# A change to a kernel

A Trainium2 kernel in raw Bass. Each change is traced through the code before it is run; then its result is given, and at the end why.

## The inputs

From the reference program:

~~~python
D_MODEL = 1024
BATCH = 1
SEQ = 512
DEPTH = 1
CTX_LEN = 256
GRID_W = 64
D_MIX = D_MODEL
D_ATTN = D_MIX // 2
D_CONV = D_MIX - D_ATTN
HEAD_DIM = 64
N_Q_HEADS = D_ATTN // HEAD_DIM
N_KV_HEADS = 2
GROUP = N_Q_HEADS // N_KV_HEADS
ROPE_AXIS_DIM = HEAD_DIM // 2
ROPE_THETA = 10000.0
Q_BLOCK = 128
CONV_WIDTH = 31
CONV_PAD = (CONV_WIDTH - 1) // 2
EPS = 1e-6
Q_LO, Q_HI = 0, D_ATTN
K_LO, K_HI = Q_HI, Q_HI + N_KV_HEADS * HEAD_DIM
V_LO, V_HI = K_HI, K_HI + N_KV_HEADS * HEAD_DIM
ZA_LO, ZA_HI = V_HI, V_HI + D_ATTN
GLU_LO, GLU_HI = ZA_HI, ZA_HI + 2 * D_CONV
ZC_LO, ZC_HI = GLU_HI, GLU_HI + D_CONV
D_IN = ZC_HI
N_MIXERS = 2
MIX_WIDTH = 3 * D_MODEL // 4
MEM_WIDTH = D_MODEL - MIX_WIDTH
MEM_HEADS = 4
MEM_HEAD_DIM = MEM_WIDTH // MEM_HEADS
MEM_TOKENS = 256
RWKV_HEADS = MIX_WIDTH // HEAD_DIM
DECAY_LORA = 64
ICLR_LORA = 64
GATE_LORA = 128
RWKV_COLS = 3 * MIX_WIDTH + DECAY_LORA + ICLR_LORA + GATE_LORA
RWKV_IN = RWKV_COLS + MEM_WIDTH
D_FF = 4 * D_MODEL
def setup_inputs(seed=0):
    out = dict(first_inputs(seed))
    for name, value in second_inputs(seed + 1).items():
        if name != "x":
            out[name + "_2"] = value
    return out
def setup_inputs(seed=0):
    import zlib
    import numpy as np
    out = dict(_drawn_inputs(seed))
    spreads = {}
    factors = {'ctx': 3.117,
     'b_mod': 2.964,
     'q_norm_w': 8.0,
     'k_norm_w': 8.0,
     'conv_b': 7.034,
     'conv_ln_w': 3.613,
     'conv_ln_b': 8.0,
     'b_pw': 5.864,
     'mem_norm_g_2': 8.0,
     'mem_q_norm_g_2': 8.0,
     'mem_k_norm_g_2': 8.0,
     'rw_w2_2': 4.837,
     'rw_a0_2': 3.578,
     'rw_k_k_2': 11.239,
     'rw_lnx_g_2': 11.696,
     'rw_lnx_b_2': 55.264,
     'norm_ffn_g_2': 3.637,
     'rw_r_k_2': 3.107}
    for name, (base, spread) in spreads.items():
        noise = np.random.default_rng([zlib.crc32(name.encode()), seed]).standard_normal(out[name].shape)
        drawn = base * np.exp(spread * noise) if base else spread * noise
        out[name] = jnp.asarray(drawn.astype(out[name].dtype))
    for name, factor in factors.items():
        out[name] = (out[name] * factor).astype(out[name].dtype)
    return out
~~~

## The kernel

This version passes the check below. Parts that the changes do not touch are left out, as marked.

~~~python
from contextlib import ExitStack
import numpy as np
import concourse.bass as bass
from concourse import mybir
F32 = mybir.dt.float32
F32R = mybir.dt.float32r
ALU = mybir.AluOpType
ACT = mybir.ActivationFunctionType
AX = mybir.AxisListType.X
P = 128
D = 1024
DK = D // P
# ... lines 13 to 23 left out
NP = 6
C = 64
NC = S // C
G = 4
PARITIES = 2
HEADS = 2
LEVELS = (2, 4, 8, 16, 32)
# ... lines 31 to 46 left out
MU_CHAIN = 2 * len(LEVELS)
ROTATE_7 = -1
TURN_LAG, VALUE_LAG = 2, 3
PROBS, TURNED = 2 * VALUE_LAG, 4
# ... lines 51 to 69 left out
TAB = [("cos", S), ("sin", S), ("reset", S), ("rot", P), ("heads", P), ("ones", P), ("ident", P),
       ("eye", C), ("before", C), ("upto", C), ("m1", C), ("m1t", C)] + [(f"m{b}", C) for b in LEVELS]
# ... lines 72 to 77 left out
BLOCKS = (["kmem0", "kmem1"]
# ... lines 79 to 88 left out
BLOCK_AT = {n: i for i, n in enumerate(BLOCKS)}
# ... lines 90 to 92 left out
SPLIT_AT = {n: i for i, n in enumerate(SPLIT)}
# ... lines 94 to 97 left out
BEFORE = [max((a for a in range(b) if SLOT[a] == SLOT[b]), default=None) for b in range(len(BLOCKS))]
OUT_ORDER = (4, 5, 6, 7, 0, 1, 2, 3)
CAT_ORDER = (0, 1, 2, 3, 4, 6, 7, 5)
BESIDE_CHAIN = [[("k", 2, 4)], [("k", 4, 6)], [("k", 6, DK)], [("r", 0, 2)], [("r", 2, 5)], [("r", 5, DK)]]
CHAIN = range(1, NC - 1)
assert len(BESIDE_CHAIN) == len(CHAIN) and MU_CHAIN + len(CHAIN) + 4 == MUNITS + MAHEAD + 1
def beside_chain(p, x):
    return f"{x}_{p + 2}" if p + 2 < NP else {"k": "qm0", "r": "qm1"}[x]
def beside_level(p, b):
    last = {LEVELS[0]: ["gm"], LEVELS[1]: ["gv"], LEVELS[3]: ["gg"]}.get(b, []) if p else []
    following = {LEVELS[1]: ["v"], LEVELS[3]: ["bon"]}.get(b, []) if p + 1 < NP else []
    return [f"{x}_{p - 1}" for x in last] + [f"{x}_{p + 1}" for x in following]
QZ_BLOCKS = [f"q{j}" for j in range(NQ)] + [f"zc{i}" for i in range(CK)] + [f"za{j}" for j in range(NQ)]
def psum_order():
    o = [(n, 1, None) for n in ("mem_sum", "ctx_sum", "kmem0", "kmem1", "hs0", "hs1")]
    rotation = [None]
    def add(*names):
        o.extend((n, 1, rotation[0]) for n in names)
    add("shift_lo", "shift_hi", "x_sum", "scale_lo", "scale_hi", "shift_t", "scale_t", "vmem")
    for i in range(CK):
        add(f"a{i}", f"g{i}")
    add("kx", "kc", "hs2", "rot0", "hs3", "vx", "v_lo")
    for n, x in enumerate(QZ_BLOCKS):
        add(x)
        if n == 0:
            add("v_hi")
        elif n <= NQ:
            add(f"hs{3 + n}", f"rot{n}")
    add("gate_lo", "gate_hi")
    for u in range(STEPS + VALUE_LAG):
        if u < STEPS:
            for h in range(2):
                o.append((f"s{u}_{h}", 2, 2 * h))
        t, v = u - TURN_LAG, u - VALUE_LAG
        for h in range(2):
            if 0 <= t < STEPS:
                for x in range(2):
                    o.append((f"pt{t}_{h}_{x}", 1, 4 + x))
            if h == 0 and v >= 0 and v % QT == 0:
                o.append((f"o{v // QT}", 1, 6))
        if u in BESIDE_ATTENTION:
            o.append((BESIDE_ATTENTION[u], 1, 7))
    add(*(f"out{m}" for m in range(DK)), "h1_sum", "wdad", "gd")
    side = [0]
    def aside(*names):
        for n in names:
            o.append((n, 1, side_banks[0][side[0] % len(side_banks[0])]))
            side[0] += 1
    side_banks = [(4, 5)]
    def memory_unit(i):
        if i < MUNITS:
            aside(f"e{i}")
        if 0 <= i - MAHEAD < MUNITS:
            aside(f"et{i - MAHEAD}")
        v = i - MAHEAD - 1
        if v >= 0 and v % 8 == 0:
            o.append((f"mo{v // 8}", 1, 7))
    add(*(f"{x}_0" for x in "kwArv"), "kks_0", "bon_0", *(f"{x}_1" for x in "wAkr"), "kks_1")
    for p in range(NP):
# ... lines 157 to 163 stand in the diff
            o.extend((f"y{b}_{p}_{h}", 1, first + h) for h in range(HEADS))
            aside(*beside_level(p, b))
            if final:
                memory_unit(2 * n)
            if b == LEVELS[2]:
                aside(f"mv_{p}")
            if b != LEVELS[-1]:
                o.extend((f"x{b}_{p}_{h}", 2, (first + 2 * h + 2) % 4) for h in range(HEADS))
            else:
                o.extend((f"xf_{p}_{h}", 1, 2 + h) for h in range(HEADS))
            if final:
                memory_unit(2 * n + 1)
        o.extend((f"wu_{p}_{h}", 1, h) for h in range(HEADS))
        if p + 2 < NP:
            aside(f"w_{p + 2}", f"A_{p + 2}")
        if not final:
            aside(beside_chain(p, "k"))
        o.append((f"gr_{p}", 2, 2))
        o.append((f"f_{p}", 2, 0))
        o.append((f"yu_{p}", 2, 4 if final else 6))
        if final:
            side_banks[0] = (6, 3)
        for n in CHAIN:
            o.append((f"h_{p}_{n}", 1, n % 2))
            if n == CHAIN[0]:
                o.append((f"yh_{p}", 1, 2))
            if n == G and p == NP - 2:
                aside("hs8")
            aside(*(beside_chain(p, x) for x, lo, hi in BESIDE_CHAIN[n - 1] if lo == 0 and not final))
            if final:
                memory_unit(MU_CHAIN + n - 1)
        if p + 2 < NP:
            aside(f"kks_{p + 2}")
        elif not final:
            aside("hs9")
    for n, x in enumerate(("gm", "gv", "gg")):
        memory_unit(MU_CHAIN + len(CHAIN) + n)
        o.append((f"{x}_{NP - 1}", 1, n % 2))
    memory_unit(MU_CHAIN + len(CHAIN) + 3)
    rotation[0] = None
    add(*(f"mix{m}" for m in range(DK)), "h2_sum")
    for h in range(HALVES):
        add(*(f"up{m}" for m in range(h * FH_TILES, (h + 1) * FH_TILES)), *(f"down{h}_{m}" for m in range(DK)))
    return o
def tiles(name):
    kind = name.split("_")[0]
    if kind in ("nf", "na", "ka", "gr", "f", "yu") or kind.startswith("x") and kind[1:].isdigit():
        return 4
    if kind in ("xf", "mv", "wu", "h", "yh") and name.count("_") >= 1 or kind.startswith("y") and kind[1:].isdigit():
        return 2
    return 2 if kind.startswith("o") and kind[1:].isdigit() else 1
def psum_plan():
    last, fulls, frees, at, plan = [None] * 8, [0] * 8, [0] * 8, 0, {}
    for name, n, pinned in psum_order():
        here = at % 8 if pinned is None else at % 8 % 7 if pinned == ROTATE_7 else pinned
        fulls[here] += tiles(name)
        frees[here] += 1
        before = []
        for b in range(here, here + n):
            if last[b] is not None and last[b] not in before:
                before.append(last[b])
            last[b] = name
        assert name not in plan, name
        plan[name] = (here, n, fulls[here], frees[here], before)
# ... lines 228 to 235 left out
def build(nc, small, tables, xT, ctxT, memT, weights, saved, outT):
    plan = psum_plan()
    with ExitStack() as ctx:
# ... lines 239 to 300 left out
        B = [region(at + i * S, NC, C) for i in range(2)]; at += 2 * S
        KD = [region(at + i * S, NC, C) for i in range(2)]; at += 2 * S
        AR = [region(at, 2, NC, C)]; at += 2 * S
        AV, KKN = region(at, S), region(at + S, S); at += 2 * S
        AR.append(region(at, 2, NC, C)); at += 2 * S
# ... lines 306 to 308 left out
        H = region(at, NC, C); at += S
        BV = [BV0, TB[:, TAT["cos"][0]:TAT["cos"][0] + S]]
        half = at
        TM, TAM, WU = (region(half + i * 2 * S, G, HEADS, 2 * C) for i in range(3))
# ... lines 313 to 315 left out
        NT, Y, TK, TV, MAK, MRK = (region(at + i * S, NC, C) for i in range(6)); at += 6 * S
        GT, RP, FB = (region(at + i * S, NC, C) for i in range(3)); at += 3 * S
        def heads_first(x):
            return x.rearrange("p (h c) t -> p h c t", h=HEADS)
        def pairs_first(x):
            return x.rearrange("p (c h) t -> p c h t", h=HEADS)
        XT, XN = (heads_first(XX[:, i, :].rearrange("p (n t) -> p n t", t=C)) for i in range(2))
        NT, Y, MAK, MRK = map(heads_first, (NT, Y, MAK, MRK))
        TK, TV = map(pairs_first, (TK, TV))
# ... lines 325 to 354 left out
        def mask(name, *times):
            m = tab(name)
            for _ in times:
                m = m[:, None]
            return m.to_broadcast([P, *times, C])
        def rows(half):
            return slice(half * DH, (half + 1) * DH)
        def by_head(name):
            return bank(name).rearrange("p (h c k t) -> p h c k t", h=HEADS, c=G, k=2)
        def flipped(name):
            return bank(name).rearrange("p (h k c t) -> p h k c t", h=HEADS, k=2, c=G)
# ... lines 366 to 415 left out
        def is_full(name):
            return full[plan[name][0]], plan[name][2]
# ... lines 418 to 432 left out
        def free_inc(ins, name):
            ins.then_inc(free[plan[name][0]], 1)
# ... lines 435 to 441 left out
        for n, (name, frees, _) in enumerate(sigmoids):
# ... lines 443 to 447 left out
        head_at = {name: n for n, (name, _) in enumerate(heads)}
        block = ctx.enter_context(nc.Block())
        @block.sync
        def _(sp):
# ... lines 452 to 456 left out
            for b, name in enumerate(BLOCKS):
# ... lines 458 to 469 left out
                if BEFORE[b] is not None:
                    before = last_product(BLOCKS[BEFORE[b]])
                    if before in SPLIT_AT and BLOCKS[BEFORE[b]] not in ("k", "v"):
                        sp.wait_ge(w_low, SPLIT_AT[before] + 1)
                    elif before is None:
                        mod_seen += 1
                        sp.wait_ge(mod_block_used, mod_seen)
                    else:
                        sp.wait_ge(*is_full(before))
# ... lines 479 to 496 left out
        def _(pe):
            order = iter(psum_order())
            def take(name, w=None, rows=slice(0, P)):
                assert next(order)[0] == name, name
                for before in plan[name][4]:
                    pe.wait_ge(*is_free(before))
# ... lines 503 to 522 left out
            def split_product(block_name, out, high, low, order=range(DK), first=True, last=True, each=None):
# ... lines 524 to 526 left out
                for n, k in enumerate(order):
# ... lines 528 to 607 left out
            for n, x in enumerate(QZ_BLOCKS):
# ... lines 609 to 615 left out
                elif n <= NQ:
# ... lines 617 to 729 left out
            def low_rank(p):
                pe.wait_ge(low_used, 1)
                for h, x in enumerate("wA"):
# ... lines 733 to 753 left out
            QH = [(q, h) for q in range(PARITIES) for h in range(HEADS)]
            def flipped_products(p):
                a, b = AR[p % 2][:, 0], B[p % 2]
                take(f"nf_{p}")
                out = flipped(f"nf_{p}")
                for k, (x, y) in enumerate(((b, a), (a, b))):
                    for c in range(G):
                        for q, h in QH:
                            ins = pe.matmul(out[rows(1 - q), h, k, c, :], x[rows(h), 2 * c + q, :],
                                            y[rows(h), 2 * c + q, :], start=True, stop=True)
                            if (k, c) == (1, G - 1):
                                full_inc(ins, f"nf_{p}")
            def key_products(name, p, x):
                take(name)
                out = by_head(name)
# ... lines 769 to 774 left out
            def times_inverse(name, h):
                out = take(name, G * C).rearrange("p (c t) -> p c t", c=G)
# ... lines 777 to 782 left out
            def inverse_update(name, h):
                take(name)
                out = bank(name).rearrange("p (k c t) -> p k c t", k=2, t=C)
# ... lines 786 to 796 left out
            def last_update(name, h):
                out = take(name, G * C).rearrange("p (c t) -> p c t", c=G)
# ... lines 799 to 804 left out
            def masked_values(p):
                pe.wait_ge(*is_free(f"ka_{p}"))
                pe.wait_ge(*is_free(f"tv_{p}"))
                out = take(f"mv_{p}").rearrange("p (h c t) -> p h c t", h=HEADS, c=G)
                for c in range(G):
                    for h in range(HEADS):
                        for q in range(PARITIES):
                            ins = pe.matmul(out[rows(q), h, c, :], MAK[rows(q), h, c, :], TV[rows(q), c, h, :],
                                            start=True, stop=True)
                            if (c, h) == (G - 1, HEADS - 1):
# ... lines 815 to 823 left out
            def transitions(p):
                take(f"gr_{p}")
                out = by_parity(f"gr_{p}").rearrange("p q (c n) -> p q c n", c=G)
                for c in range(G):
                    for q, h in QH:
                        ins = pe.matmul(out[rows(h), q, c, :], WU[rows(q), c, h, 0:C], TM[rows(q), c, h, :],
# ... lines 830 to 832 left out
            def two_terms(name, first, second):
                take(name)
                out = by_parity(name)
                for c in range(G):
                    for n, (x, y) in enumerate((first, second)):
                        for q, h in QH:
                            ins = pe.matmul(out[rows(h), q, c * C:(c + 1) * C], x(q, c, h), y(q, c, h),
# ... lines 840 to 844 left out
            def from_state(p, n):
                for h in range(HEADS):
                    ins = pe.matmul(yh[rows(h), n * C:(n + 1) * C], state(n)[rows(h)], RP[rows(h), n, :],
# ... lines 848 to 850 left out
            def next_state(p, n):
                out = take(f"h_{p}_{n}", C)
                for h in range(HEADS):
# ... lines 854 to 865 left out
            for p in range(NP):
# ... lines 867 to 869 left out
                key_products(f"na_{p}", p, B[p % 2])
                pe.wait_ge(kd_ready, p + 1)
                key_products(f"ka_{p}", p, KD[p % 2])
                v3 = V0.rearrange("p (c t) -> p c t", c=NC)
                for x, src in (("ta", AR[p % 2][:, 0]), ("tb", B[p % 2]), ("tk", KD[p % 2]), ("tv", v3)):
                    if x == "tv":
# ... lines 876 to 878 left out
                for b in LEVELS:
                    for h in range(HEADS):
# ... lines 881 to 885 left out
                    if p and b == LEVELS[0]:
                        gn_mean(p - 1)
                    if p and b == LEVELS[1]:
                        gn_square(p - 1)
                    if p and b == LEVELS[3]:
                        gate_low_rank(p - 1)
                    if p + 1 < NP and b == LEVELS[1]:
                        project_part(f"v_{p + 1}", 0, DK // 2)
                    if p + 1 < NP and b == LEVELS[3]:
                        bonus_sum(p + 1)
                    if p == NP - 1:
                        memory_unit(2 * LEVELS.index(b))
                    if b == LEVELS[2]:
                        masked_values(p)
                    for h in range(HEADS):
                        pe.wait_ge(*is_free(f"y{b}_{p}_{h}"))
                        if b != LEVELS[-1]:
# ... lines 903 to 905 left out
                        if p + 1 < NP and b == LEVELS[1] and h == 0:
                            project_part(f"v_{p + 1}", DK // 2, DK)
                    if p == NP - 1:
                        memory_unit(2 * LEVELS.index(b) + 1)
                    prev = b
                for h in range(HEADS):
# ... lines 912 to 919 left out
                for h in range(HEADS):
                    pe.wait_ge(*is_free(f"wu_{p}_{h}"))
                pe.wait_ge(*is_free(f"tb_{p}"))
                pe.wait_ge(*is_free(f"na_{p}"))
# ... lines 924 to 926 left out
                two_terms(f"f_{p}", (lambda q, c, h: TM[rows(q), c, h, 0:C], lambda q, c, h: WU[rows(q), c, h, C:2 * C]),
                          (lambda q, c, h: TK[rows(q), c, h, :], lambda q, c, h: TV[rows(q), c, h, :]))
                two_terms(f"yu_{p}", (lambda q, c, h: WU[rows(q), c, h, C:2 * C], lambda q, c, h: TM[rows(q), c, h, C:2 * C]),
                          (lambda q, c, h: TV[rows(q), c, h, :], lambda q, c, h: MRK[rows(q), h, c, :]))
# ... lines 931 to 954 left out
                elif p + 1 < NP:
                    head_sums(9)
            for n, step in enumerate((gn_mean, gn_square, gate_low_rank)):
# ... lines 958 to 985 left out
        def _(act):
# ... lines 987 to 991 left out
            def rms(name, out, w, scale, eps, done):
                act.wait_ge(*is_full(name))
                free_inc(act.activation(out, bank(name, w), ACT.Ln, bias=eps, scale=scale), name)
# ... lines 995 to 1013 left out
            def head_squares(name, w=S, weight=None, rot_before=None):
# ... lines 1015 to 1017 left out
                if weight is not None:
                    if rot_before is not None:
                        act.wait_ge(*is_free(rot_before))
                    free_inc(act.activation(QW[:, 0:w], bank(name, w), ACT.Copy, scale=weight), name)
# ... lines 1022 to 1026 left out
            def copy_out(name, out, w=None, src=None):
                act.wait_ge(*is_full(name))
                free_inc(act.activation(out, bank(name, w) if src is None else src, ACT.Copy), name)
# ... lines 1030 to 1047 left out
            def modulation_rows(g, rows):
                for i, h in enumerate(("lo", "hi")):
                    act.wait_ge(*is_full(f"{g}_{h}"))
                    free_inc(act.activation(rows[0:2, i * S:(i + 1) * S], bank(f"{g}_{h}", S, slice(0, 2)),
# ... lines 1052 to 1055 left out
            def weights_high(q):
# ... lines 1057 to 1059 left out
                elif group(q) == 0:
                    act.wait_ge(*is_full("x_sum"))
                elif group(q) == 1:
                    act.wait_ge(*is_full("cvar"))
                elif group(q) == 2:
# ... lines 1065 to 1076 left out
            for n, x in enumerate(IN_BLOCKS):
# ... lines 1078 to 1098 left out
            def exp_scores(i, out, name, w):
                free_inc(act.activation(out, bank(name, w), ACT.Exp,
# ... lines 1101 to 1104 left out
            for u in range(STEPS + TURN_LAG):
                for h in range(2):
                    i = 2 * u + h
                    if u < STEPS:
                        act.wait_ge(negmax, i + 1)
                        if i >= PROBS:
                            before = i - PROBS
                            act.wait_ge(*is_full(f"pt{before // 2}_{before % 2}_1"))
# ... lines 1113 to 1129 left out
                    for n in (u - 11, u - 10):
                        sigmoid_end(f"conv{n}")
            weights_high(SPLIT_AT["out0"])
            weights_high(SPLIT_AT["out0"] + 1)
            for k in OUT_ORDER:
                act.wait_ge(*is_free(f"o{k}" if k < NQ else f"pw{k - NQ}"))
                act.activation(OUTH[:, k, :], CAT[:, k, :], ACT.Copy).then_inc(out_high, 1)
            for m in range(DK):
                if m + 2 < DK:
                    weights_high(SPLIT_AT["out0"] + m + 2)
                act.wait_ge(*is_free(f"out{m}"))
                act.activation(SQ1[:, m, :], X[:, m, :], ACT.Square).then_inc(res_squares, 1)
            weights_high(SPLIT_AT["wdad"])
            weights_high(SPLIT_AT["gd"])
            rms("h1_sum", RS[:, 0, :], S, 1.0 / D, EPS, rstd)
            act.wait_ge(x_saved, 16 * DK)
            for k in range(DK):
                act.wait_ge(normed, 3 + DK + k)
                act.activation(UHX[:, k, :], U[:, k, :], ACT.Copy).then_inc(u_high, 1)
            def shift_start(name, n, out):
                act.wait_ge(*is_full(name))
                act.activation(out, bank(name), ACT.Copy, scale=MU1[:, n:n + 1]).then_inc(partial, 1)
                if group(SPLIT_AT[name] + 2) == 2:
                    weights_high(SPLIT_AT[name] + 2)
            act.wait_ge(consts_ready, 1)
            shift_start("wdad", MU_WDAD, T1)
            shift_start("gd", MU_GD, T2)
            act.wait_ge(*is_free("wdad"))
            sigmoid("wd", T1[0:DH, :], scale=-2.0, rows=slice(0, DH))
            act.wait_ge(*is_free("gd"))
            sigmoid("gd_sig", T2, out=SGD)
            def memory_unit(i):
                if i < MUNITS:
                    act.wait_ge(negmax, 2 * STEPS + i + 1)
                    if i > MAHEAD:
                        act.wait_ge(*is_full(f"et{i - MAHEAD - 1}"))
                    exp_scores(i, MPR[:, i % (MAHEAD + 1), :], f"e{i}", SM)
                if 0 <= i - MAHEAD < MUNITS:
                    copy_out(f"et{i - MAHEAD}", MPT[:, (i - MAHEAD) % 2, :], SM)
            def values_out(p):
                copy_out(f"yu_{p}", CAT[:, p, :].rearrange("p (c q t) -> p q c t", c=G, q=PARITIES),
                         src=by_parity(f"yu_{p}")[:, :, 0:G * C].rearrange("p q (c t) -> p q c t", c=G))
            def pair_inputs(p):
                if p:
                    act.wait_ge(ab_ready, p)
                    act.wait_ge(r_ready, p)
                for i, (x, out) in enumerate((("w", EL), ("A", AV))):
                    act.wait_ge(*is_full(f"{x}_{p}"))
                    sigmoid(f"{x}_{p}", bank(f"{x}_{p}"), out=out, bias=NEG[:, i * NP + p:i * NP + p + 1])
                if p >= 2:
                    values_out(p - 2)
                shift_start(f"k_{p}", MU_PAIR + 3 * p, K0)
                act.wait_ge(scan_done, p + 1)
                act.activation(T1, T1, ACT.Exp, scale=-DECAY)
                link(act.activation(EL, LG, ACT.Exp, scale=-DECAY))
                act.activation(LG, LG, ACT.Exp, scale=DECAY).then_inc(exps_done, 1)
                act.wait_ge(*is_free(f"k_{p}"))
                if p:
# ... lines 1188 to 1193 stand in the diff
                               bias=float(0.5 * np.log(KK_SCALE))).then_inc(kk_rs, 1)
            def pair_values(p):
                if p:
                    act.wait_ge(*is_full(f"tv_{p - 1}"))
                    act.wait_ge(*is_free(f"bon_{p - 1}"))
                shift_start(f"v_{p}", MU_PAIR + 3 * p + 2, V0)
            def gn_squares(p):
                act.wait_ge(*is_free(f"gm_{p}"))
                act.activation(HS[:, 1, :], CAT[:, p, :], ACT.Square).then_inc(gn_sq, 1)
# ... lines 1203 to 1215 stand in the diff
                                 src=bank(f"mv_{p}").rearrange("p (h c t) -> p c h t", c=G, h=HEADS))
                    if p and b == LEVELS[0]:
                        gn_squares(p - 1)
                    if p and b == LEVELS[1]:
                        gn_rstd(p - 1)
                    if p == NP - 1:
                        memory_unit(2 * LEVELS.index(b))
                        memory_unit(2 * LEVELS.index(b) + 1)
                    if p + 1 < NP and b == LEVELS[1]:
                        pair_values(p + 1)
                for h in range(HEADS):
                    copy_out(f"wu_{p}_{h}", WU[:, :, h, :], src=bank(f"wu_{p}_{h}").rearrange("p (c n) -> p c n", c=G))
                if p + 2 < NP:
                    pair_inputs(p + 2)
                else:
                    values_out(p)
                if p == NP - 2:
                    head_norm("qm0")
                    head_norm("qm1")
            def mixed_high(k):
                act.activation(CATH[:, k, :], CAT[:, k, :], ACT.Copy).then_inc(cat_high, 1)
            act.wait_ge(*is_free(f"gr_{NP - 2}"))
            for n in range(len(CHAIN)):
                memory_unit(MU_CHAIN + n)
                if n < NP - 1:
                    act.wait_ge(*is_free(f"gg_{n}"))
                    mixed_high(n)
            weights_high(SPLIT_AT["mix0"])
            memory_unit(MU_CHAIN + len(CHAIN))
            gn_squares(NP - 1)
            memory_unit(MU_CHAIN + len(CHAIN) + 1)
            gn_rstd(NP - 1)
            memory_unit(MU_CHAIN + len(CHAIN) + 2)
            for j in range(2):
                act.wait_ge(*is_free(f"mo{j}"))
                mixed_high(NP + j)
            act.wait_ge(*is_free(f"gg_{NP - 1}"))
            mixed_high(CAT_ORDER[-1])
            for q in range(SPLIT_AT["mix0"], len(SPLIT)):
                name = SPLIT[q - 1]
                if name.startswith("mix"):
                    m = int(name[3:])
                    act.wait_ge(*is_free(name))
                    act.activation(SQ2[:, m, :], X[:, m, :], ACT.Square).then_inc(res_squares, 1)
                    if m == DK - 1:
                        rms("h2_sum", RS[:, 1, :], S, 1.0 / D, EPS, rstd)
                        for k in range(DK):
                            act.wait_ge(normed, 3 + 2 * DK + k)
                            act.activation(UH[:, k, :], U[:, k, :], ACT.Copy).then_inc(u_high, 1)
                if name.startswith("up"):
                    m = int(name[2:])
                    t = m % FH_TILES
                    act.wait_ge(*is_full(name))
                    free_inc(act.activation(FS[:, t, :], bank(name), ACT.Relu), name)
                    act.wait_ge(*is_free(name))
                    act.activation(FS[:, t, :], FS[:, t, :], ACT.Square).then_inc(h_relu, 1)
                    act.wait_ge(h_relu, m + 1)
                    act.activation(FH[:, t, :], FS[:, t, :], ACT.Copy).then_inc(h_high, 1)
# ... lines 1274 to 1276 left out
        def _(vec):
# ... lines 1278 to 1295 left out
            def add_squares(tiles, m, ready):
# ... lines 1297 to 1299 left out
                ins = vec.tensor_tensor(tiles[:, 0, :], tiles[:, 0, :], tiles[:, m, :], ALU.add)
# ... lines 1301 to 1321 left out
            for i in range(2):
                vec.wait_ge(head_rs, i + 1)
                free_inc(scaled_product(KMEM[:, i, :], bank(f"kmem{i}", SM), col("mkn"), HR[:, i, 0:SM]), f"kmem{i}")
# ... lines 1325 to 1327 left out
            for k in range(DK):
                ins = vec.tensor_tensor(U[:, k, :], X[:, k, :], RS[:, 0, :], ALU.mult)
            link(ins)
            def modulation_columns(g, i, bias):
                vec.wait_ge(*is_full(f"{g}_t"))
                b = cols(bias, 0, DK)[:, :, None].to_broadcast([P, DK, 2])
                free_inc(vec.tensor_tensor(MOD[:, i], bank(f"{g}_t", 2 * DK).rearrange("p (k w) -> p k w", k=DK),
# ... lines 1335 to 1363 left out
            def glu(i):
# ... lines 1365 to 1367 left out
                free_inc(vec.tensor_tensor(GLU[:, i, PAD:PAD + S], bank(f"a{i}"), s, ALU.mult), f"a{i}")
            def convolve(i, lo, hi):
                vec.wait_ge(*is_free(f"a{i}"))
                sums = (CV[:, i, :], CT)
                for t in range(lo, hi):
# ... lines 1373 to 1380 left out
                    elif t == 1:
# ... lines 1382 to 1389 left out
            def rotary(n, rs):
                link(vec.tensor_tensor(T1, QW[:], tab("cos"), ALU.mult))
                vec.wait_ge(*is_full(f"rot{n}"))
                free_inc(vec.tensor_tensor(T2, bank(f"rot{n}"), tab("sin"), ALU.mult), f"rot{n}")
# ... lines 1394 to 1402 left out
            for n, x in enumerate(IN_BLOCKS):
# ... lines 1404 to 1407 left out
                if x == "k":
# ... lines 1409 to 1413 left out
                    free_inc(scaled_product(KTT[:, 0:SC], bank("kc", SC), col("kn"), HR[:, 1, 0:SC]), "kc")
                if n > SPLIT_AT["q0"] and n <= SPLIT_AT["q0"] + NQ:
                    queries(int(IN_BLOCKS[n - 1][1]))
                if x[0] == "z":
# ... lines 1418 to 1420 left out
                    free_inc(vec.tensor_tensor(out[:, int(x[2]), :], bank(x), s, ALU.mult), x)
# ... lines 1422 to 1448 left out
            def gated_heads(j):
                vec.wait_ge(*is_full(f"o{j}"))
                free_inc(vec.tensor_tensor(CAT[:, j, :], bank(f"o{j}"), ZA[:, j, :], ALU.mult), f"o{j}")
            vec.wait_ge(*is_free("za3"))
            for u in range(STEPS + VALUE_LAG):
                if u >= QT + VALUE_LAG and (u - VALUE_LAG) % QT == 0:
                    gated_heads((u - VALUE_LAG) // QT - 1)
                if 15 <= u < 15 + CK:
                    n = u - 15
                    vec.wait_ge(*is_full(f"pw{n}"))
                    free_inc(scaled_product(CAT[:, NQ + n, :], bank(f"pw{n}"), col("b_pw", n), ZC[:, n, :], ALU.add),
                             f"pw{n}")
                if u == 7:
# ... lines 1462 to 1464 left out
                    free_inc(ins, "cmean")
# ... lines 1466 to 1489 left out
            for n, k in enumerate(OUT_ORDER):
# ... lines 1491 to 1495 left out
            for m in range(DK):
# ... lines 1497 to 1499 left out
                free_inc(scaled_sum(X[:, m, :], bank(f"out{m}"), MOD[:, 2, m, 0:1], X[:, m, :]), f"out{m}")
# ... lines 1501 to 1516 left out
            free_inc(shift_end("wdad", 1, MU_WDAD, T1), "wdad")
# ... lines 1518 to 1520 left out
            free_inc(shift_end("gd", 2, MU_GD, T2), "gd")
# ... lines 1522 to 1526 left out
            def memory_queries(i):
                vec.wait_ge(head_rs, 9 + i)
                free_inc(scaled_product(QM[:, i, :], bank(f"qm{i}"), col("mqn"), HR[:, i, :]), f"qm{i}")
            def memory_heads(j):
                vec.wait_ge(*is_full(f"mo{j}"))
                free_inc(vec.tensor_copy(CAT[:, NP + j, :], bank(f"mo{j}")), f"mo{j}")
# ... lines 1533 to 1539 left out
            def pair_input(p, x):
                i = "krv".index(x)
                free_inc(shift_end(f"{x}_{p}", 3 + 3 * p + i, MU_PAIR + 3 * p + i, (K0, R0, V0)[i]), f"{x}_{p}")
            def weights_after(p, x):
                if group(SPLIT_AT[f"{x}_{p}"] + 2) == 2:
                    weights_low(SPLIT_AT[f"{x}_{p}"] + 2)
# ... lines 1546 to 1553 left out
            def changed_key(p):
                vec.wait_ge(sig_out, sig_at[f"A_{p}"][0] + 1)
                link(vec.tensor_scalar(QW[:], AV, col("k_a", p), KA1[:, p:p + 1], ALU.mult, ALU.add))
                vec.wait_ge(*is_free(f"k_{p}"))
                link(vec.tensor_tensor(QW[:], QW[:], K0, ALU.mult))
                vec.wait_ge(*is_free(f"r_{p}"))
                scaled_product(T2, R0, col("r_k", p), QW[:]).then_inc(bonus_in, 1)
            def least_norm(p):
                vec.wait_ge(*is_full(f"kks_{p}"))
                free_inc(vec.tensor_scalar(HR[:, 0, :], bank(f"kks_{p}"), KK_LEAST, None, ALU.max), f"kks_{p}")
            def bonus(p):
# ... lines 1565 to 1568 left out
                free_inc(vec.tensor_tensor(BV[p % 2], bank(f"bon_{p}"), V0, ALU.mult), f"bon_{p}")
            def decayed_r(p):
                vec.wait_ge(exps_done, p + 1)
                vec.tensor_copy(ELC[p % 2], EL[:, C - 1:S:C])
                if p >= 2:
                    vec.wait_ge(*is_full(f"ka_{p - 2}"))
                vec.tensor_tensor(AR[p % 2][:, 1], chunks(R0), chunks(EL), ALU.mult).then_inc(r_ready, 1)
            def unit_key(p):
                vec.wait_ge(kk_rs, p + 1)
                scaled_product(KKN, K0, col("k_k", p), HR[:, 0, :]).then_inc(key_step, 1)
            def decayed_a(p):
                vec.wait_ge(key_step, 3 * p + 1)
                if p >= 2:
                    vec.wait_ge(*is_full(f"ta_{p - 2}"))
                vec.scalar_tensor_tensor(out=AR[p % 2][:, 0], in0=chunks(KKN), scalar=-1.0, in1=chunks(T1),
                                         op0=ALU.mult, op1=ALU.mult).then_inc(key_step, 1)
            def decayed_b(p):
                vec.wait_ge(key_step, 3 * p + 2)
                vec.tensor_tensor(KKN, KKN, AV, ALU.mult).then_inc(key_step, 1)
                vec.wait_ge(key_step, 3 * p + 3)
                if p >= 2:
                    vec.wait_ge(*is_full(f"tb_{p - 2}"))
                vec.tensor_tensor(B[p % 2], chunks(KKN), chunks(LG), ALU.mult).then_inc(ab_ready, 1)
            def gn_centre(p):
                vec.wait_ge(*is_full(f"gm_{p}"))
                free_inc(scaled_sum(CAT[:, p, :], bank(f"gm_{p}"), -1.0 / DH, CAT[:, p, :]), f"gm_{p}")
            def gn_finish(p):
                o = CAT[:, p, :]
                vec.wait_ge(gn_rs, p + 1)
                link(scaled_product(o, o, col("lnx_g", p), HR[:, 1, :]))
                scaled_sum(o, o, col("lnx_b", p), BV[p % 2], ALU.add).then_inc(gn_done, 1)
            def gate(p):
                o = CAT[:, p, :]
                vec.wait_ge(gn_done, p + 1)
                vec.wait_ge(*is_full(f"gg_{p}"))
                free_inc(vec.tensor_tensor(o, bank(f"gg_{p}"), o, ALU.mult), f"gg_{p}")
            def mixed_low(n):
                k = CAT_ORDER[n]
                vec.wait_ge(cat_high, n + 1)
                vec.tensor_tensor(CATL[:, k, :], CAT[:, k, :], CATH[:, k, :].bitcast(F32), ALU.subtract
                                  ).then_inc(cat_low, 1)
            for p in range(2):
                denominator(f"w_{p}")
                denominator(f"A_{p}")
                running_sums(p)
                for x in "kr":
                    pair_input(p, x)
                    weights_after(p, x)
                changed_key(p)
                least_norm(p)
                if p == 0:
                    pair_input(0, "v")
                    weights_after(0, "v")
                    bonus(0)
                    decayed_r(0)
                    unit_key(0)
                    decayed_a(0)
                    decayed_b(0)
                else:
                    decayed_r(1)
            for p in range(NP):
                vec.wait_ge(*is_full(f"nf_{p}"))
                vec.tensor_tensor(NT, flipped(f"nf_{p}")[:, :, 0], mask("before", HEADS, G), ALU.mult)
                free_inc(vec.tensor_tensor(XN, flipped(f"nf_{p}")[:, :, 1], mask("m1", HEADS, G), ALU.mult), f"nf_{p}")
                vec.wait_ge(*is_full(f"na_{p}"))
# ... lines 1634 to 1646 stand in the diff
                        vec.wait_ge(*is_full(name))
                        free_inc(vec.tensor_tensor(Y[:, h], bank(name, G * C).rearrange("p (c t) -> p c t", c=G),
# ... lines 1649 to 1658 stand in the diff
                        decayed_b(p + 1)
                    for h in range(HEADS):
                        if b != LEVELS[-1]:
                            name = f"x{b}_{p}_{h}"
                            vec.wait_ge(*is_full(name))
                            new, old = (y[:, at:at + 2 * (S - b)].rearrange("p (k n) -> p k n", k=2)[:, :, 0:G * C]
                                        .rearrange("p k (n two b) -> p k n two b", two=2, b=b)[:, :, :, 0, :]
                                        for y, at in ((bank_on(name), b), (work, XX_AT + h * G * C + b)))
                        else:
                            name = f"xf_{p}_{h}"
                            vec.wait_ge(*is_full(name))
                            new, old = (y.rearrange("p (n two b) -> p n two b", two=2, b=b)[:, :, 1, :]
                                        for y in (bank(name, G * C), XX[:, 0, h * G * C:(h + 1) * G * C]))
                        free_inc(vec.tensor_tensor(old, new, old, ALU.add), name)
                    if p and b == LEVELS[2]:
                        gn_finish(p - 1)
                    if p and b == LEVELS[3]:
                        gate(p - 1)
# ... lines 1677 to 1690 stand in the diff
                vec.wait_ge(*is_full(f"f_{p}"))
                elc = ELC[p % 2].rearrange("p (c q) -> p q c", q=PARITIES)[:, :, :, None].to_broadcast([P, PARITIES, G, C])
                free_inc(vec.tensor_tensor(by_pair(FB), by_parity(f"f_{p}")[:, :, 0:G * C].rearrange(
                    "p q (c t) -> p q c t", c=G), elc, ALU.mult), f"f_{p}")
                free_inc(vec.tensor_tensor(by_pair(RP), gr[:, :, :, C:2 * C], by_pair(AR[p % 2][:, 1]),
                                           ALU.add), f"gr_{p}")
                for n in CHAIN:
                    name = f"h_{p}_{n}"
                    vec.wait_ge(*is_full(name))
                    free_inc(scaled_sum(H[:, n + 1, :], bank(name, C), ELC[p % 2][:, n:n + 1], FB[:, n, :]), name)
                    if p == NP - 1:
                        memory_unit(MU_CHAIN + n - 1)
                    if p == NP - 2 and n == G:
                        memory_queries(0)
                    if p + 2 < NP:
                        if n == 1:
                            denominator(f"w_{p + 2}")
                        if n == 2:
                            denominator(f"A_{p + 2}")
                        if n == 3:
                            running_sums(p + 2)
                        if n == 4:
# ... lines 1713 to 1730 stand in the diff
            for n in range(3):
                mixed_low(n)
            weights_low(SPLIT_AT["mix0"])
            gn_finish(NP - 1)
            gate(NP - 1)
            memory_heads(1)
            for n in range(3, DK - 1):
                mixed_low(n)
            mixed_low(DK - 1)
            vec.wait_ge(x_in, 32)
            for q in range(SPLIT_AT["mix0"], len(SPLIT) + 1):
                name = SPLIT[q - 1]
                if name.startswith("mix"):
                    m = int(name[3:])
                    vec.wait_ge(*is_full(name))
                    free_inc(vec.tensor_tensor(X[:, m, :], bank(name), X[:, m, :], ALU.add), name)
                    if m > 1:
                        add_squares(SQ2, m - 1, (res_squares, DK + m))
                    if m == DK - 1:
                        add_squares(SQ2, m, (res_squares, DK + m + 1))
                        normalise(5, 1, "g_ffn", lambda k: normed_low(2, k))
                if name.startswith("up"):
                    m = int(name[2:])
                    t = m % FH_TILES
                    vec.wait_ge(h_high, m + 1)
                    vec.tensor_tensor(FL[:, t, :], FS[:, t, :], FH[:, t, :].bitcast(F32), ALU.subtract
                                      ).then_inc(h_low, 1)
                if name.endswith(f"_{DOWN_BLOCKS - 1}"):
                    product = name.rsplit("_", 1)[0]
                    m = int(product.split("_")[1])
                    vec.wait_ge(*is_full(product))
                    free_inc(vec.tensor_tensor(X[:, m, :], bank(product), X[:, m, :], ALU.add), product)
                if q + 1 < len(SPLIT):
                    weights_low(q + 1)
def tables_of_shapes():
    t = {}
    tok = np.arange(S)
    dim = np.arange(P) % DH
    half = DH // 2
    freq = (10000.0 ** (-(np.arange(0, half, 2, dtype=np.float32)) / np.float32(half))).astype(np.float32)
    pos = np.where((dim < half)[:, None], (tok // GRID_W)[None, :], (tok % GRID_W)[None, :]).astype(np.float32)
    ang = pos * freq[dim % (half // 2)][:, None]
    t["cos"], t["sin"] = np.cos(ang), np.sin(ang)
    t["reset"] = np.broadcast_to((tok % C != 0).astype(np.float32), (P, S))
    rot = np.zeros((P, P), np.float32)
    for d in range(P):
        if d % half < half // 2:
            rot[d + half // 2, d] = -1.0
            rot[d, d + half // 2] = 1.0
    t["rot"] = rot
    r, c = np.arange(P)[:, None], np.arange(P)[None, :]
    t["heads"] = r // DH == c // DH
    t["ones"] = np.ones((P, P))
    t["ident"] = r == c
    r, c = np.arange(P)[:, None] % C, np.arange(C)[None, :]
    t["eye"] = r == c
    t["before"] = r < c
    t["upto"] = r <= c
# ... lines 1789 to 1791 left out
    for b in LEVELS:
# ... lines 1793 to 1799 left out
def kernel(**inputs):
# ... lines 1801 to 1814 left out
    def block(name):
# ... lines 1816 to 1820 left out
        for i, g in enumerate(("shift", "scale", "gate")):
# ... lines 1822 to 1874 left out
    vec = {
        "norm_w": columns(a["norm_w"][0]), "b_shift": columns(b_mod[0:D]), "b_scale": columns(b_mod[D:2 * D]),
        "b_gate": columns(b_mod[2 * D:]), "qn": columns(two([a["q_norm_w"][0]] * 2)),
        "kn": columns(two([a["k_norm_w"][0]] * 2)), "conv_b": columns(a["conv_b"][0]),
        "ln_w": columns(a["conv_ln_w"][0]), "ln_b": columns(a["conv_ln_b"][0]), "b_pw": columns(a["b_pw"][0]),
        "conv_w": conv_w.T.reshape(CK, P, TAPS).transpose(1, 0, 2).reshape(P, -1),
# ... lines 1881 to 1901 left out
~~~

## The check

Each version is built for the chip and then run in the instruction-level simulator with its race detector on. The run must end, and the outputs must be finite and agree with the reference within bounds. A version can fail by a data race, a semaphore race, a deadlock, NaN or inf, wrong values, a read of memory that it has not written, or a refusal by the build. The simulator fills memory that was never written with NaN and refuses most reads of bytes that still belong to an earlier tile.

## Change 1, to the kernel above

~~~diff
--- before.py
+++ after.py
@@ -157,7 +157,7 @@
         final = p == NP - 1
         if final:
             side_banks[0] = (4, 5, 6)
-        o.extend([(f"nf_{p}", 2, 0), (f"na_{p}", 2, 2), (f"ka_{p}", 2, 4)])
+        o.extend([(f"nf_{p}", 2, 0), (f"na_{p}", 2, 2), (f"ka_{p}", 2, 6)])
         o.extend((f"{x}_{p}", 1, n) for n, x in enumerate(("ta", "tb", "tk", "tv")))
         for n, b in enumerate(LEVELS):
             first = n % 2 * 2
@@ -1188,6 +1188,7 @@
                     act.wait_ge(*is_full(f"kks_{p - 1}"))
                 act.activation(HS[:, 0, :], K0, ACT.Square, scale=col("k_k", p)).then_inc(kk_sq, 1)
                 shift_start(f"r_{p}", MU_PAIR + 3 * p + 1, R0)
+            def key_norm(p):
                 act.wait_ge(*is_free(f"kks_{p}"))
                 link(act.activation(HR[:, 0, :], HR[:, 0, :], ACT.Ln, scale=KK_SCALE))
                 act.activation(HR[:, 0, :], HR[:, 0, :], ACT.Exp, scale=-0.5,
@@ -1203,13 +1204,17 @@
             def gn_rstd(p):
                 rms(f"gv_{p}", HR[:, 1, :], S, 1.0 / DH, GN_EPS, gn_rs)
             pair_inputs(0)
+            key_norm(0)
             pair_values(0)
             pair_inputs(1)
+            key_norm(1)
             for p in range(NP):
                 if p:
                     act.wait_ge(*is_full(f"yu_{p - 1}"))
                 for x, out in (("ta", TAM[:, :, :, 0:C]), ("tb", TM[:, :, :, 0:C]), ("tk", TK), ("tv", TV)):
                     copy_out(f"{x}_{p}", out, src=bank(f"{x}_{p}").rearrange("p (c h t) -> p c h t", c=G, h=HEADS))
+                if p and p + 1 < NP:
+                    key_norm(p + 1)
                 for b in LEVELS:
                     if b == LEVELS[3]:
                         copy_out(f"mv_{p}", TAM[:, :, :, C:2 * C],
@@ -1634,13 +1639,10 @@
                 link(vec.tensor_tensor(XT, by_head(f"na_{p}")[:, :, :, 0], mask("m1t", HEADS, G), ALU.mult))
                 x3 = XX.rearrange("p k (n t) -> p (k n) t", t=C)
                 vec.tensor_tensor(x3, x3, mask("eye", 2 * NC), ALU.add).then_inc(x_first, 1)
-                free_inc(vec.tensor_tensor(TM[:, :, :, C:2 * C].rearrange("p c h t -> p h c t"),
-                                           by_head(f"na_{p}")[:, :, :, 1], mask("upto", HEADS, G), ALU.mult),
-                         f"na_{p}")
-                vec.wait_ge(*is_full(f"ka_{p}"))
-                vec.tensor_tensor(MAK, by_head(f"ka_{p}")[:, :, :, 0], mask("before", HEADS, G), ALU.mult)
-                free_inc(vec.tensor_tensor(MRK, by_head(f"ka_{p}")[:, :, :, 1], mask("upto", HEADS, G), ALU.mult),
-                         f"ka_{p}")
+                late = p + 1 if p and p + 1 < NP else None
+                if late:
+                    least_norm(late)
+                    pair_input(late, "r")
                 for b in LEVELS:
                     for h in range(HEADS):
                         name = f"y{b}_{p}_{h}"
@@ -1649,10 +1651,23 @@
                                                    mask(f"m{b}", G), ALU.mult), name)
                     if p and b == LEVELS[0]:
                         gn_centre(p - 1)
+                    if b == LEVELS[0]:
+                        free_inc(vec.tensor_tensor(TM[:, :, :, C:2 * C].rearrange("p c h t -> p h c t"),
+                                                   by_head(f"na_{p}")[:, :, :, 1], mask("upto", HEADS, G), ALU.mult),
+                                 f"na_{p}")
+                    if b == LEVELS[1]:
+                        vec.wait_ge(*is_full(f"ka_{p}"))
+                        vec.tensor_tensor(MAK, by_head(f"ka_{p}")[:, :, :, 0], mask("before", HEADS, G), ALU.mult)
+                        free_inc(vec.tensor_tensor(MRK, by_head(f"ka_{p}")[:, :, :, 1], mask("upto", HEADS, G),
+                                                   ALU.mult), f"ka_{p}")
                     if p == NP - 1:
                         memory_unit(2 * LEVELS.index(b))
                     if p + 1 < NP and b == LEVELS[1]:
                         decayed_a(p + 1)
+                        if late:
+                            changed_key(late)
+                            decayed_r(late)
+                            weights_after(late, "r")
                     if p + 1 < NP and b == LEVELS[2]:
                         pair_input(p + 1, "v")
                     if p + 1 < NP and b == LEVELS[3]:
@@ -1677,14 +1692,14 @@
                     if p == NP - 1:
                         memory_unit(2 * LEVELS.index(b) + 1)
                     if p + 1 < NP:
-                        if b == LEVELS[2]:
-                            weights_after(p + 1, "v")
                         if b == LEVELS[0]:
                             unit_key(p + 1)
                         if b == LEVELS[3]:
                             bonus(p + 1)
                 def by_pair(x):
                     return x.rearrange("p (c q) t -> p q c t", q=PARITIES)
+                if p + 1 < NP:
+                    weights_after(p + 1, "v")
                 vec.wait_ge(*is_full(f"gr_{p}"))
                 gr = by_parity(f"gr_{p}").rearrange("p q (c n) -> p q c n", c=G)
                 vec.tensor_tensor(by_pair(GT), gr[:, :, :, 0:C], mask("eye", PARITIES, G), ALU.add).then_inc(gt_ready, 1)
@@ -1713,18 +1728,10 @@
                             pair_input(p + 2, "k")
                         if n == 5:
                             weights_after(p + 2, "k")
-                if p + 2 < NP:
-                    pair_input(p + 2, "r")
                 vec.wait_ge(*is_free(f"yu_{p}"))
                 vec.wait_ge(*is_full(f"yh_{p}"))
                 free_inc(vec.tensor_tensor(CAT[:, p, :], bank(f"yh_{p}"), CAT[:, p, :], ALU.add), f"yh_{p}")
-                if p + 2 < NP:
-                    weights_after(p + 2, "r")
-                if p + 2 < NP:
-                    changed_key(p + 2)
-                    least_norm(p + 2)
-                    decayed_r(p + 2)
-                elif p + 1 < NP:
+                if p == NP - 2:
                     memory_queries(1)
             memory_unit(MU_CHAIN + len(CHAIN))
             gn_centre(NP - 1)
~~~

### Trace

1. The diff, hunk by hunk.
 - `psum_order`: `ka_{p}` moves from banks 4,5 to banks 6,7. `nf_{p}` stays at 0,1, `na_{p}` at 2,3, and `ta, tb, tk, tv` at 0,1,2,3.
 - ScalarE, `pair_inputs`: the tail (Ln and Exp on `HR[:, 0, :]`, increment of `kk_rs`) becomes `key_norm(p)`.
 - ScalarE, calls: `key_norm(0)` and `key_norm(1)` come at the start. For p = 1..4, `key_norm(p + 1)` comes after the four copies out of `ta..tv`.
 - VectorE, before the levels: the masks of `na` (into `TM`) and `ka` (into `MAK`, `MRK`) go, with the `full` wait of `ka` and both frees. For p = 1..4, `least_norm(p+1)` and `pair_input(p+1, "r")` come in.
 - VectorE, in the levels: the `na` mask and its free stand at b = 2, after the y loop. The `ka` masks and free stand at b = 4. `changed_key`, `decayed_r` and `weights_after(late, "r")` stand at b = 4.
 - VectorE, level end: `weights_after(p + 1, "v")` moves from b = 8 to after the levels.
 - VectorE, after the chain: the `r` input, `changed_key`, `least_norm` and `decayed_r` for p+2 go. `memory_queries(1)` is guarded by `p == NP - 2`.

2. Bank bookkeeping for p = 0. `psum_plan` records in `before` the last name on each bank that a new name covers, and `take` runs `for before in plan[name][4]: pe.wait_ge(*is_free(before))`. After `("na_0", 2, 2)`, last[2] = last[3] = `na_0`. After `("ka_0", 2, 6)`, last[6] = last[7] = `ka_0`. Then `ta_0` at bank 0 and `tb_0` at bank 1 have before = [`nf_0`], while `tk_0` at bank 2 and `tv_0` at bank 3 have before = [`na_0`].

3. Who frees `na_0`? Its one `free_inc` is the mask into `TM[:, :, :, C:2 * C]`. It raises `free[2]`, since plan["na_0"][0] = 2. The definition line of `is_free` is left out, but plan holds the running free count in its fourth field and all takes use it as the release of the named product. `free[2]` reaches that count only when `na_0` is released, because earlier users are already counted in `frees[2]`.

4. Can VectorE reach that free while PE stands at `tk_0`? VectorE at p = 0 waits full `nf_0`, writes `NT` and `XN`, and frees `nf_0`. It then waits full `na_0`, writes `XT`, and increments `x_first`. `late` is None at p = 0. It enters `for b in LEVELS` with b = 2: for h = 0, name = `y2_0_0`, then `vec.wait_ge(*is_full(name))`. The moved `TM` mask stands after both passes of that h loop, so `y2_0_0` and `y2_0_1` must be full before `na_0` is released.

5. Can PE write `y2_0_0` earlier than `tk_0`? `psum_order` lists `nf_0, na_0, ka_0, ta_0, tb_0, tk_0, tv_0`, and only then `y2_0_0` and `y2_0_1`. `assert next(order)[0] == name` forces PE to take them in that order. The printed PE loop agrees: `for x, src in (("ta", ...), ("tb", ...), ("tk", ...), ("tv", ...))` precedes `for b in LEVELS`. PE's reordering does not help. The Trainium skill's TensorE page allows only weight loads to be pulled ahead, with matmuls in program order, and here PE's stream itself stands at a semaphore wait.

6. The cycle, with names: PE at `take("tk_0")` waits for `na_0` free. VectorE frees `na_0` only after `y2_0_0` is full. PE issues `y2_0_0` only after `tk_0` and `tv_0`. Does another engine free bank 2 meanwhile? ScalarE runs `copy_out` on `ta_0` and `tb_0` (banks 0 and 1), then waits full `tk_0`, so it also stops. In the old code the `na` mask ran before the levels, with `ka_0` full already guaranteed by earlier PE work, and no such loop existed. This cycle holds on every schedule.

7. The `ka` move for p < 5. Banks 6 and 7 are next taken by `yu_p` at the end, while side products rotate over (4, 5). `ka` is freed at b = 4, and before that free no name listed in the levels of p < 5 sits on 6 or 7. `masked_values` at b = 8 waits `is_free(f"ka_{p}")`; VectorE frees it at b = 4 without needing b = 8. That placement is sound for p < 5.

8. The same for p = 5. `side_banks[0] = (4, 5, 6)`. Level b = 2 lists `gm_4`, then `e0`, then, after the x2 products, `e1`. Three or more consecutive side takes cover all residues mod 3, so one lands on bank 6 with before = `ka_5`. `ka_5` is released only at b = 4, after VectorE has seen `y4_5_0` and `y4_5_1` full. PE issues those after `e1`. This is a second cycle of the same kind, met later.

9. `HR[:, 0, :]` for p+1. `least_norm(p+1)` writes it in pair p before the levels. `key_norm(p+1)` waits `is_free(f"kks_{p+1}")`, reads it and increments `kk_rs`. `unit_key(p+1)` at the end of b = 2 waits `kk_rs`, count p+2. The calls give key_norm(0), (1), then (2)..(5), one increment each, so the count agrees.

10. `r` input at p = 1: `pair_input(2, "r")` needs full `r_2`. In `psum_order`, `r_2` is an aside in the chain of p = 0 at n = 4, so it is produced before pair 1. `R0` is started on ScalarE in `pair_inputs(2)`, issued after the `wu_0` copies. `changed_key(2)` waits free `k_2`, which is released in pair 0's chain, and free `r_2`, which is released just above. These need nothing from later in pair 1. `decayed_r` waits `exps_done`, from the same `pair_inputs`. Some of the helper bodies are left out, so data orders on `QW` and `T2` are not fully closed here.

11. Weighing. The cycle of step 6 is certain and arises in the first pair, before any moved pair input runs. The cycle of step 8 would follow only if the first did not stop the run. No race was found in printed lines ahead of it. The work before pair 0 is not altered, except that `key_norm(0)` and `key_norm(1)` keep their places as calls. The forecast is a deadlock: PE at `tk_0`, VectorE at `y2_0_0`, ScalarE at `tk_0` full.

Verdict before the run: it deadlocks (chance of passing: 2 in 100).

### Result

The version deadlocked.

~~~text
DeadlockException: Deadlock detected!
simulate(): machine quiescent with 27 timeline(s) still parked — deadlock:
  core 0 I-10984: parked on SemWait { wait: SyncWait { sync_type: semaphore, id: 100, ant_name: Some("psum_full0"), wait_mode: sem_ge_imm, wait_value: Some(33), wait_reg: None }, receive_overhead_ns: 7 }
  core 0 I-244: parked on SemWait { wait: SyncWait { sync_type: semaphore, id: 173, ant_name: Some("weights_low_ready"), wait_mode: sem_ge_imm, wait_value: Some(40), wait_reg: None }, receive_overhead_ns: 0 }
  core 0 I-2502: parked on SemWait { wait: SyncWait { sync_type: semaphore, id: 110, ant_name: Some("psum_free2"), wait_mode: sem_ge_imm, wait_value: Some(27), wait_reg: None }, receive_overhead_ns: 29 }
[cut]
~~~

## Trying a fix

Steps 3 to 6 found it: `psum_free2` at 27 is `tk_0` awaiting `na_0`; `psum_full0` at 33 is `y2_0_0`. The message is cut. `tk` and `tv` need banks 4 and 5, which keeps the late mask; step 8's slip goes if bank 6 is withheld until `y4`.

~~~diff
--- before.py
+++ after.py
@@ -156,11 +156,11 @@
     for p in range(NP):
         final = p == NP - 1
-        if final:
-            side_banks[0] = (4, 5, 6)
         o.extend([(f"nf_{p}", 2, 0), (f"na_{p}", 2, 2), (f"ka_{p}", 2, 6)])
-        o.extend((f"{x}_{p}", 1, n) for n, x in enumerate(("ta", "tb", "tk", "tv")))
+        o.extend((f"{x}_{p}", 1, n) for n, x in zip((0, 1, 4, 5), ("ta", "tb", "tk", "tv")))
         for n, b in enumerate(LEVELS):
             first = n % 2 * 2
             o.extend((f"y{b}_{p}_{h}", 1, first + h) for h in range(HEADS))
+            if final and b == LEVELS[1]:
+                side_banks[0] = (4, 5, 6)
             aside(*beside_level(p, b))
             if final:
~~~

Bank 2 is next taken by `x2_0_0`, after the y products, so `na_0` can be released. Banks 4 and 5 may still hold `r_{p+1}` and `kks_{p+1}`, but VectorE frees both before the levels. In pair 5, bank 6 joins only after `y4`, when `ka_5` can be freed. The first deadlock may have hidden a race around the later `changed_key`, whose other readers are left out; that is the main risk. Chance of passing: 72 in 100.

The patched version passed the check.

The pass bears out the forecast: no deadlock and no race around the later `changed_key` in this run; the patched version was not run on a chip. "`tk` and `tv` need banks 4 and 5" is too strong, since releasing `na_{p}` before the levels breaks the cycle too. The patch cures both faults and keeps the late masks. It gives up side bank 6 at b = 2 of pair 5, so `e1` waits for `gm_4`. Neither of its two edits was tested alone.

## Why change 1 failed

The deciding rule comes from the code: `take` waits for the release of the bank's previous product, and PE's order is fixed. A release may not stand behind a wait for a product that PE takes after it reuses the bank. Before the change, both masks released their banks ahead of the levels. The Trainium skill's TensorE page keeps matmuls in program order, so a chip would hang on the same semaphores (not run).

The trace in hindsight. The trace's forecast of a deadlock was right. Step 6 decided it, built on steps 2 to 5.

Step 3 rested on the left-out `is_free`. The fix's reading of the counts 27 and 33 rests on it too, and on the left-out value of `STEPS` and the left-out end of `psum_plan`. Step 10 left the data orders on `QW` and `T2` open; the deadlock in pair 0 did not settle them, and the patched version's pass shows no race there in the simulator.

Step 8's second cycle follows from the printed order: `gm_4`, `e0` and `e1` cover banks 4, 5, 6, all before `y4_5_0`. It was never reached. The patched version lacks it, because the side products stay on banks 4 and 5 until the `y4_5_*` products are listed.

To carry over. When the release of a PSUM product is moved behind a wait for a later product, list every product PE takes after the first until the awaited one is full, the awaited one and side products included, and check that none covers a bank of the first.
